# A change to a kernel

A Trainium2 kernel in raw Bass. Each change is traced through the code before it is run; then its result is given, and at the end why.

## The inputs

From the reference program:

~~~python
D_MODEL = 1024
BATCH = 1
SEQ = 256
DEPTH = 2
N_META = 16
D_FF = 2816
NORM_EPS = 1e-6
RET_HEADS = 4
RET_DK = 128
RET_DV = 128
RET_CHUNK = 128
GDN_HEADS = 4
GDN_DK = 128
GDN_DV = 128
GDN_CONV = 4
GDN_CHUNK = 64
GDN_QKV = 2 * GDN_HEADS * GDN_DK + GDN_HEADS * GDN_DV
SWA_HEADS = 8
SWA_KV_HEADS = 2
SWA_DH = 64
SWA_WINDOW = 128
SB_HEADS = 8
SB_DH = 64
ATT_BLOCK = 128
AB_WIDTHS = (RET_HEADS * RET_DK, RET_HEADS * RET_DK, RET_HEADS * RET_DV, RET_HEADS * RET_DV,
             GDN_QKV, GDN_HEADS * GDN_DV, GDN_HEADS, GDN_HEADS)
AB_IN = 2 * RET_HEADS * RET_DK + 2 * RET_HEADS * RET_DV + GDN_QKV + GDN_HEADS * GDN_DV + 2 * GDN_HEADS
AB_OUT = RET_HEADS * RET_DV + GDN_HEADS * GDN_DV
CD_WIDTHS = (SWA_HEADS * SWA_DH, SWA_KV_HEADS * SWA_DH, SWA_KV_HEADS * SWA_DH,
             SB_HEADS * SB_DH, SB_HEADS * SB_DH, SB_HEADS * SB_DH)
CD_IN = SWA_HEADS * SWA_DH + 2 * SWA_KV_HEADS * SWA_DH + 3 * SB_HEADS * SB_DH
_drawn_inputs = setup_inputs
def setup_inputs(seed: int = 0) -> dict:
    key = jax.random.key(seed)
    ks = jax.random.split(key, 16)
    f32 = jnp.float32
    n_even = (DEPTH + 1) // 2
    n_odd = DEPTH // 2
    def dense(k, shape, fan_in):
        return jax.random.normal(k, shape, f32) * fan_in ** -0.5
    x = jax.random.normal(ks[0], (BATCH, SEQ, D_MODEL), f32)
    meta_tokens = jax.random.normal(ks[1], (N_META, D_MODEL), f32)
    norm_gains = 1.0 + 0.01 * jax.random.normal(ks[2], (DEPTH, 6, D_MODEL), f32)
    ffn_w_gate = dense(ks[3], (DEPTH, 2, D_MODEL, D_FF), D_MODEL)
    ffn_w_up = dense(ks[4], (DEPTH, 2, D_MODEL, D_FF), D_MODEL)
    ffn_w_down = dense(ks[5], (DEPTH, 2, D_FF, D_MODEL), D_FF)
    ab_w_in = dense(ks[6], (n_even, D_MODEL, AB_IN), D_MODEL)
    ab_conv_w = dense(ks[7], (n_even, GDN_CONV, GDN_QKV), GDN_CONV)
    ab_a_log = jnp.log(jax.random.uniform(ks[8], (n_even, GDN_HEADS), f32, 1.0, 16.0))
    dt = jnp.exp(jax.random.uniform(ks[9], (n_even, GDN_HEADS), f32, math.log(1e-3), math.log(1e-1)))
    ab_dt_bias = dt + jnp.log(-jnp.expm1(-dt))
    ab_out_norm = 1.0 + 0.01 * jax.random.normal(ks[10], (n_even, GDN_DV), f32)
    ab_w_out = dense(ks[11], (n_even, AB_OUT, D_MODEL), AB_OUT)
    cd_w_in = dense(ks[12], (n_odd, D_MODEL, CD_IN), D_MODEL)
    cd_sinks = jax.random.normal(ks[13], (n_odd, SWA_HEADS), f32)
    cd_w_out = dense(ks[14], (n_odd, CD_OUT, D_MODEL), CD_OUT)
    return {"x": x, "meta_tokens": meta_tokens, "norm_gains": norm_gains,
            "ffn_w_gate": ffn_w_gate, "ffn_w_up": ffn_w_up, "ffn_w_down": ffn_w_down,
            "ab_w_in": ab_w_in, "ab_conv_w": ab_conv_w, "ab_a_log": ab_a_log, "ab_dt_bias": ab_dt_bias,
            "ab_out_norm": ab_out_norm, "ab_w_out": ab_w_out,
            "cd_w_in": cd_w_in, "cd_sinks": cd_sinks, "cd_w_out": cd_w_out}
def setup_inputs(seed=0):
    import zlib
    import numpy as np
    out = dict(_drawn_inputs(seed))
    spreads = {}
    factors = {'ab_out_norm': 8.0, 'cd_sinks': 8.0}
    for name, (base, spread) in spreads.items():
        noise = np.random.default_rng([zlib.crc32(name.encode()), seed]).standard_normal(out[name].shape)
        drawn = base * np.exp(spread * noise) if base else spread * noise
        out[name] = __import__('jax').numpy.asarray(drawn.astype(out[name].dtype))
    for name, factor in factors.items():
        out[name] = (out[name] * factor).astype(out[name].dtype)
    return out
~~~

## The kernel

This version passes the check below. Parts that the changes do not touch are left out, as marked.

~~~python
from contextlib import ExitStack
import concourse.bass as bass
from concourse import mybir
import numpy as np
F32 = mybir.dt.float32
F32R = mybir.dt.float32r
ALU = mybir.AluOpType
ACT = mybir.ActivationFunctionType
AX = mybir.AxisListType
P = 128
N_META = 16
SEQ = 256
T = N_META + SEQ
D = 1024
KD = D // P
FF = 2816
KF = FF // P
EPS = 1e-6
CB = 256
KH = KF // 2
RAW = KH * CB
NRAW = 4
NW = 2
NPAIR = FF // CB
NBLK = D // CB
BANK = 512
LN_HALF = float(np.log(0.5))
LN_QSCALE = float(-0.5 * np.log(128.0))
EXP_SET = "natural_log_exp_and_others"
SILU_SET = "silu_and_others"
AB_IN = 4104
CD_IN = 2304
AB_CHUNKS = AB_IN // CB
CD_CHUNKS = CD_IN // CB
SUBLAYERS = [("ffn", 0), ("ab", 0), ("ffn", 0), ("ffn", 1), ("cd", 1), ("ffn", 1)]
SIZES = {"ffn": 2 * NPAIR + 2 * NBLK, "ab": AB_CHUNKS + NBLK, "cd": CD_CHUNKS + NBLK}
HR = HG = 4
TAIL = 32
TP = 2 * P + TAIL
N_MASKS = 8
UPPER, UPPER32, LOWER, LOWER32, DIAG16, MERGE = 0, 1, 2, 3, 4, 5
TOK = [(0, P), (P, P), (2 * P, T - 2 * P)]
AB_FIRST = {"rq": 0, "rk": 512, "rv": 1024, "rg": 1536, "gq": 2048, "gk": 2560, "gv": 3072, "gz": 3584}
AB_ROLE = [("rq", 0), ("rq", 1), ("rk", 0), ("rk", 1), ("rv", 0), ("rv", 1), ("gk", 0), ("rg", 0),
           ("gk", 1), ("rg", 1), ("gq", 0), ("gz", 0), ("gq", 1), ("gz", 1), ("gv", 0), ("gv", 1)]
AB_CONV = [n for n, (what, _) in enumerate(AB_ROLE) if what in ("gq", "gk", "gv")]
AB_GATES = [n for n, (what, _) in enumerate(AB_ROLE) if what in ("rg", "gz")]
AB_ROT, AB_V = range(0, 4), range(4, 6)
HS, DH = 8, 64
WINDOW = 128
NEG = -1e30
SB_TILES = [(0, 0), (P, P), (T - P, 2 * P)]
SBW = sum(T - q0 for _, q0 in SB_TILES)
CD_ORDER = [3, 5, 4, 6, 2, 0, 1, 7, 8]
# ... lines 55 to 85 left out
class Steps:
    def __init__(self, engine, sem):
        self.engine, self.sem, self.n, self.loop = engine, sem, 0, 0
    def done(self, ins):
        ins.then_inc(self.sem, 1)
        self.n += 1
        self.engine.wait_ge(self.sem, self.n + self.loop)
    def enter(self, i, steps):
        self.loop, self.until = i * steps, self.n + steps
    def leave(self, steps, count):
        assert self.n == self.until
        self.n += steps * (count - 1)
        self.loop = 0
def build(nc, a, c, out):
    ctx = ExitStack()
    place = [nc.sbuf_base + (-nc.sbuf_base) % 64]
    def at(name, shape, dtype, where):
        return nc.alloc_sbuf_tensor_at(name, shape, dtype, offset=where)
    def sb(name, free, dtype=F32, parts=P):
        size = 4
        for n in free:
            size *= n
        t = at(name, [parts, *free], dtype, place[0])
        place[0] += size + (-size) % 64
        return t
    def sem(name):
        return ctx.enter_context(nc.semaphore(name))
    with ctx:
# ... lines 114 to 119 left out
        u_lo = sb("u_lo", [KD, T], F32R)
        ss = sb("ss", [T])
        lnv = sb("lnv", [T])
        rstd = sb("rstd", [2, T])
        ident = sb("ident", [P])
        ones = sb("ones", [P])
        gains = sb("gains", [12 * KD])
        masks = sb("masks", [N_MASKS, P])
# ... lines 128 to 179 left out
        PP = sb("PP", [2, 9, P])
        XX = sb("XX", [2, 9, P])
        R = sb("R", [9, P])
        ktail = sb("ktail", [8, P])
        vnew = sb("vnew", [HG, P])
        S = sb("S", [HG, P])
# ... lines 186 to 189 left out
        O = gv[:, :, :].rearrange("p h t -> p (h t)").rearrange("p (n c) -> p n c", c=P)
# ... lines 191 to 198 left out
        before = sb("before", [SBW])
# ... lines 200 to 211 left out
        ps = ctx.enter_context(nc.psum_tensor("ps", [P, 8, BANK], F32))
# ... lines 213 to 221 left out
        s_lo = sem("lo_split")
# ... lines 223 to 344 left out
        UNITS = 4
        def unit_shape(u):
            return ((8, P), (4, 2 * P), (4, 2 * P), (2, T))[u]
        def unit_scores(u):
            if u == 0:
                return [(4 * z, ps[:, z, :].rearrange("p (n c) -> p n c", c=P)) for z in range(2)]
            n, keys = unit_shape(u)
            return [(0, ps[:, 0:n, 0:keys])]
        def unit_probs(u):
            n, keys = unit_shape(u)
            return probs[:, u % 2, 0:n * keys].rearrange("p (n c) -> p n c", c=keys)
        GROUPS = ((0, 4), (4, 8), (8, 9))
        def blocks(bank, lo_, hi_):
            return ps[:, bank, 0:(hi_ - lo_) * P].rearrange("p (n c) -> p n c", c=P)
        def over(col, shape):
            return col.unsqueeze(2).to_broadcast(shape)
        def mask(n, count):
            return masks[:, n:n + 1, :].to_broadcast([P, count, P])
        subs, n, f = [], 0, 0
        for kind, layer in SUBLAYERS:
            subs.append((kind, n, layer, f))
            n += SIZES[kind]
            f += kind == "ffn"
        n_chunks = n
        def rows(n):
            for kind, b, _, _ in subs:
                if b <= n < b + SIZES[kind]:
                    return KH if kind == "ffn" and n - b >= 2 * NPAIR else KD
        def gain(layer, s, m):
            g = (layer * 6 + s) * KD + m
            return gains[:, g:g + 1]
        def norm_of(k):
            return 2 * (k % 3)
        def sum_bank(kind):
            return {"ffn": 1, "ab": 6, "cd": 7}[kind]
        def tokens(k):
            return slice(N_META if k == len(subs) - 1 else 0, T)
        def out_tokens(k):
            return slice(N_META if k >= len(subs) - 2 else 0, T)
        def rstd_two(slot, tok=slice(0, T)):
            return rstd[:, slot:slot + 1, tok].to_broadcast([P, 2, tok.stop - tok.start])
        def two(b, tok=slice(0, T)):
            return ps[:, b:b + 2, tok]
        def pair_banks(j):
            return 4 - 4 * (j % 2)
        ffn_tokens = [tokens(k) for k, (kind, _, _, _) in enumerate(subs) if kind == "ffn"]
        def block_at(kind, i):
            return {"ffn": (0, 1, 2, 3), "ab": (2, 3, 0, 1), "cd": (0, 2, 1, 3)}[kind][i]
        XB = 2
        @block.sync
        def _(sp):
            sp.dma_start(ident[:, :], c["c_ident"]).then_inc(s_const, 16)
            sp.dma_start(x_tok[:, 0, :], a["x"][0, 0:P, :]).then_inc(s_in, 16)
            sp.dma_start(x_tok[:, 1, :], a["x"][0, P:2 * P, :]).then_inc(s_in, 16)
# ... lines 399 to 401 left out
            def load(n, src, i=0):
                sp.wait_ge(s_lo, n + 1 + i * NRAW)
                dst = raw[:, n % NRAW, 0:rows(n) * CB].rearrange("p (k c) -> p k c", c=CB)
                sp.dma_start(dst, src).then_inc(s_raw[n % NRAW], 16)
            for k, (kind, b, layer, f) in enumerate(subs):
                if kind == "ffn":
                    wg = a["ffn_w_gate"][layer, f % 2].rearrange("(k p) c -> p k c", p=P)
# ... lines 409 to 425 left out
                    for blk in range(NBLK):
                        for half in range(2):
                            load(b + 2 * NPAIR + 2 * blk + half,
                                 wd[:, half * KH:(half + 1) * KH, blk * CB:(blk + 1) * CB])
                if kind == "ab":
                    w_in = a["ab_w_in"][0].rearrange("(k p) c -> p k c", p=P)
                    w_out = a["ab_w_out"][0].rearrange("(k p) c -> p k c", p=P)
# ... lines 433 to 440 left out
                    for i in range(NBLK):
                        c0 = block_at("ab", i) * CB
                        load(b + AB_CHUNKS + i, w_out[:, :, c0:c0 + CB])
                if kind == "cd":
# ... lines 445 to 467 left out
        def _(pool):
            step = Steps(pool, s_pool)
            pool.memset(ones[:, :], 1.0).then_inc(s_ones, 1)
            def scale_y(k):
                pool.wait_ge(s_rstd, 2 * k)
                for g in (2, 3):
                    m, tok = slice(2 * g, 2 * g + 2), out_tokens(k - 1)
                    pool.tensor_tensor(yT[:, m, tok], yT[:, m, tok], rstd_two(0, tok), ALU.mult).then_inc(s_yr, 1)
            for k, (kind, b, _, _) in enumerate(subs):
                if k:
                    scale_y(k)
# ... lines 479 to 486 left out
                pool.tensor_tensor(h_sq[:, 0, 0, :], h_sq[:, 0, 0, :], h_sq[:, 0, 1, :], ALU.add).then_inc(s_hadd, 1)
                if kind == "ab":
                    pool.wait_ge(s_used, NW + b + 1)
                    pool.wait_ge(s_hsum, k + 1)
# ... lines 491 to 507 left out
                if kind == "cd":
# ... lines 509 to 512 left out
                    for x in range(2):
                        pool.wait_ge(s_ae, x + 1)
                        pool.tensor_tensor(zs[x][:, :, :], zs[x][:, :, :],
                                           before[:, :].unsqueeze(1).to_broadcast([P, 4, SBW]), ALU.mult).then_inc(s_am, 1)
            scale_y(len(subs))
        @block.scalar
        def _(act):
            step = Steps(act, s_act)
            def hi(n, i=0):
                if n >= n_chunks:
                    return
                act.wait_ge(s_raw[n % NRAW], 16 * (n // NRAW + 1) + i * 16)
                act.wait_ge(s_used, n + 1 + i * 4)
                act.activation(w_hi[:, n % NW, 0:rows(n) * CB], raw[:, n % NRAW, 0:rows(n) * CB], ACT.Copy)\
                    .then_inc(s_hi, 1)
            def silu(f, j, i=0):
                act.wait_ge(s_gs, NPAIR * f + j + 1 + i * 2)
                g = gates[:, j % 2, :, ffn_tokens[f]]
                act.activation(g, g, ACT.Silu).then_inc(s_silu, 1)
            def hidden_hi(f, j, i=0):
                act.wait_ge(s_prod, 2 + NPAIR * f + j + 1 + i * 2)
                tok = ffn_tokens[f]
                act.activation(hid_hi[:, bass.ds(i * 4 + 2 * j, 2), tok], prod[:, j % 2, :, tok], ACT.Copy)\
                    .then_inc(s_hhi, 1)
            def y_block(k, i, n):
                q, layer, blk = NBLK * k + i, subs[k][2], block_at(subs[k][0], i)
                if q >= 2:
                    act.wait_ge(s_ss, q - 1)
# ... lines 541 to 551 left out
                for m in range(2 * blk + last, 2 * blk + 2):
                    act.activation(yT[:, m, tok], ps[:, m, tok], ACT.Copy, scale=gain(layer, norm_of(k) + 1, m))
            def inverse_root(slot, bank, log_scale, tok=slice(0, T)):
                step.done(act.activation(lnv[:, tok], ps[:, bank, tok], ACT.Ln, bias=EPS, scale=1.0 / D))
                act.activation(rstd[:, slot, tok], lnv[:, tok], ACT.Exp, bias=log_scale, scale=-0.5).then_inc(s_rstd, 1)
            def post_norm(k, kind):
                act.wait_ge(s_ysum, k + 1)
                inverse_root(0, 0, LN_HALF if kind == "ffn" else 0.0, out_tokens(k))
            def pre_norm(k, kind, layer, b):
                for g in range(KD // 2):
                    act.wait_ge(s_h, KD // 2 * k + g + 1)
                    for m in (2 * g, 2 * g + 1):
                        act.activation(u_hi[:, m, :], hT[:, m, :], ACT.Copy, scale=gain(layer, norm_of(k), m))\
                            .then_inc(s_uhi, 1)
                    act.activation(h_sq[:, g, :, :], hT[:, 2 * g:2 * g + 2, :], ACT.Square).then_inc(s_hsq, 1)
                hi(b + 2)
                act.wait_ge(s_hsum, k + 1)
                inverse_root(1, sum_bank(kind), 0.0)
            def split_hi(half):
                act.wait_ge(s_m32, half + 1)
                if half == 0:
                    act.wait_ge(s_used, NW + subs[1][1] + AB_CHUNKS)
                m = slice(4 * (half % 2), 4 * (half % 2) + 4)
                act.activation(u_hi[:, m, :], yT[:, m, :], ACT.Copy).then_inc(s_mhi, 1)
            def out_projection(k, b):
                for blk in range(NBLK):
                    hi(b + blk + 2) if blk < 3 else None
                    y_block(k, blk, b + blk)
            def ab(k, b):
                act.preload_act_table_set(SILU_SET)
                to = {"rg": rg, "gz": gz, "gq": gq, "gk": gk, "gv": gv}
                def l2_square(v, x, m, count):
                    act.wait_ge(s_csilu, (1, 2, 4)[v])
                    act.activation(l2sq[:, 0:count, :], x[:, m:m + count, 0:T], ACT.Square).then_inc(s_l2sq, 1)
                def l2_root(v, count):
                    act.wait_ge(s_l2sum, v + 1)
                    if v:
                        act.wait_ge(s_l2, v)
                    o = ps[:, 0:4, 0:T] if v == 2 else ps[:, 4:6, 0:T]
                    step.done(act.activation(l2r[:, 0:count, :], o, ACT.Ln, bias=EPS))
                    act.activation(l2r[:, 0:count, :], l2r[:, 0:count, :], ACT.Exp, scale=-0.5,
                                   bias=LN_QSCALE if v == 2 else 0.0).then_inc(s_l2r, 1)
                for st in range(AB_CHUNKS + 2):
# ... lines 595 to 690 left out
                def stick_scores(x):
                    act.wait_ge(s_z, x + 1)
                    act.activation(zs[x][:, :, :], ps[:, 4:8, 0:SBW], ACT.Copy, scale=DH ** -0.5).then_inc(s_zc, 1)
                    act.wait_ge(s_zc, x + 1)
                    step.done(act.activation(lb[x][:, :, :], zs[x][:, :, :], ACT.Abs))
                    step.done(act.activation(lb[x][:, :, :], lb[x][:, :, :], ACT.Exp, scale=-1.0))
                def stick_exp(x):
                    act.wait_ge(s_aw, x + 1)
                    act.activation(zs[x][:, :, :], zs[x][:, :, :], ACT.Exp).then_inc(s_ae, 1)
                def stick_out(x):
                    act.wait_ge(s_so, x + 1)
                    act.activation(yT[:, 4 + 2 * x:6 + 2 * x, :], two(2), ACT.Copy).then_inc(s_soc, 1)
                def window_exps(u):
                    n, keys = unit_shape(u)
                    act.wait_ge(s_wm, u + 1)
                    for m in range(n):
                        act.activation(unit_probs(u)[:, m, :], unit_probs(u)[:, m, :], ACT.Exp,
                                       bias=wmx[:, u % 2, 0, m:m + 1], accum_out=wmx[:, u % 2, 2, m:m + 1])
                    act.activation(wmx[:, u % 2, 1, 0:n], wmx[:, u % 2, 3, 0:n], ACT.Exp).then_inc(s_we, 1)
# ... lines 710 to 764 left out
            act.wait_ge(s_gains, 1)
            for k, (kind, b, layer, f) in enumerate(subs):
                hi(b + 1)
                pre_norm(k, kind, layer, b)
                if kind == "ffn":
# ... lines 770 to 788 left out
                    y_block(k, NBLK - 1, b + SIZES[kind] - 1)
                elif kind == "ab":
                    ab(k, b)
                else:
                    cd(k, b)
# ... lines 794 to 798 left out
        def _(dve):
# ... lines 800 to 803 left out
            def lo(n, i=0):
                if n >= n_chunks:
                    return
                if n in [b + 2 for _, b, _, _ in subs]:
                    dve.wait_ge(s_lo, NRAW + n)
                dve.wait_ge(s_hi, n + 1 + i * 4)
                src, dst = raw[:, n % NRAW, 0:rows(n) * CB], w_lo[:, n % NW, 0:rows(n) * CB]
                dve.tensor_tensor(dst, src, w_hi[:, n % NW, 0:rows(n) * CB].bitcast(F32), ALU.subtract)\
                    .then_inc(s_lo, 1)
            def scale_gate(b, f, j, i=0):
                dve.wait_ge(s_used, NW + b + 2 * j + 1 + i * 4)
                dve.wait_ge(s_prod, NPAIR * f + j + 1 + i * 2)
                tok = ffn_tokens[f]
                dve.tensor_tensor(gates[:, j % 2, :, tok], two(pair_banks(j), tok), rstd_two(1, tok), ALU.mult)\
                    .then_inc(s_gs, 1)
            def product(b, f, j, i=0):
                dve.wait_ge(s_used, NW + b + 2 * j + 2 + i * 4)
                dve.wait_ge(s_silu, NPAIR * f + j + 1 + i * 2)
                dve.wait_ge(s_hid, NPAIR * f + j + 1 + i * 2)
                tok = ffn_tokens[f]
                to = prod[:, j % 2, :, tok]
                step.done(dve.tensor_tensor(to, gates[:, j % 2, :, tok], two(pair_banks(j) + 2, tok), ALU.mult))
                dve.tensor_tensor(to, to, rstd_two(1, tok), ALU.mult).then_inc(s_prod, 1)
            def hidden_lo(f, j, i=0):
                dve.wait_ge(s_hhi, NPAIR * f + j + 1 + i * 2)
                to, tok = bass.ds(i * 4 + 2 * j, 2), ffn_tokens[f]
                dve.tensor_tensor(hid_lo[:, to, tok], prod[:, j % 2, :, tok], hid_hi[:, to, tok].bitcast(F32), ALU.subtract)\
                    .then_inc(s_hid, 1)
            def add_squares(k, blk):
                q, tok = NBLK * k + blk, out_tokens(k)
                dve.wait_ge(s_ysq0, k + 1) if blk == NBLK - 1 else dve.wait_ge(s_ysq, q + 1)
                if blk == 0:
                    if k:
                        dve.wait_ge(s_ysum, k)
                    dve.tensor_tensor(ss[:, tok], y_sq[:, q % 2, 0, tok], y_sq[:, q % 2, 1, tok], ALU.add).then_inc(s_ss, 1)
                else:
                    dve.wait_ge(s_ss, q)
                    step.done(dve.tensor_tensor(ss[:, tok], ss[:, tok], y_sq[:, q % 2, 0, tok], ALU.add))
                    dve.wait_ge(s_ysq, q + 1)
                    dve.tensor_tensor(ss[:, tok], ss[:, tok], y_sq[:, q % 2, 1, tok], ALU.add).then_inc(s_ss, 1)
            def update_h(k, g):
                m, tok = slice(2 * g, 2 * g + 2), out_tokens(k - 1)
                if g < 2:
                    step.done(dve.tensor_tensor(yT[:, m, tok], yT[:, m, tok], rstd_two(0, tok), ALU.mult))
                else:
                    dve.wait_ge(s_yr, 2 * k - 3 + g)
                dve.tensor_tensor(hT[:, m, tok], hT[:, m, tok], yT[:, m, tok], ALU.add).then_inc(s_h, 1)
            def input_lo(k, layer, g):
                for m in (2 * g, 2 * g + 1):
                    dve.wait_ge(s_uhi, KD * k + m + 1)
                    dve.scalar_tensor_tensor(u_lo[:, m, :], hT[:, m, :], gain(layer, norm_of(k), m),
                                             u_hi[:, m, :].bitcast(F32), ALU.mult, ALU.subtract).then_inc(s_ulo, 1)
            def make_input(k, kind, layer):
                if k:
                    dve.wait_ge(s_rstd, 2 * k)
                for g in range(KD // 2 + 1):
                    if k and g < KD // 2:
                        update_h(k, g)
                    if g and k < len(subs):
                        input_lo(k, layer, g - 1)
            def split_lo(half):
                dve.wait_ge(s_mhi, half + 1)
                m = slice(4 * (half % 2), 4 * (half % 2) + 4)
                dve.tensor_tensor(u_lo[:, m, :], yT[:, m, :], u_hi[:, m, :].bitcast(F32), ALU.subtract).then_inc(s_mlo, 1)
            def out_projection(k, b):
                for blk in range(NBLK):
                    lo(b + blk + 2) if blk < 3 else None
                    add_squares(k, blk)
            def conv(n):
                q, (what, half) = AB_CONV.index(n), AB_ROLE[n]
                if q:
                    dve.wait_ge(s_conv, q)
                dve.wait_ge(s_used, NW + subs[1][1] + n + 1)
                dve.tensor_tensor(qraw[:, :, :], two(2 * (n % 2)), rstd_two(1), ALU.mult).then_inc(s_cx, 1)
                own = n == AB_CONV[-1]
# ... lines 879 to 883 left out
                for d in range(0 if own else 1, 4):
                    for m in range(2):
# ... lines 886 to 888 left out
                        ins = dve.scalar_tensor_tensor(acc[:, d:T], src[:, 0:T - d], w, acc[:, d:T], ALU.mult, ALU.add) \
                            if d else dve.tensor_scalar(acc, src[:, 0:T], w, None, ALU.mult)
                        if d == 3 and m == 1:
                            ins.then_inc(s_conv, 1)
                        elif m == 1:
                            step.done(ins)
            def ab(k, b):
                sm = [small[:, n, :].rearrange("p (t h) -> p t h", h=HG) for n in range(8)]
                def l2_norm(v, x, m, count):
                    dve.wait_ge(s_l2r, v + 1)
                    dve.tensor_tensor(x[:, m:m + count, 0:T], x[:, m:m + count, 0:T], l2r[:, 0:count, :], ALU.mult)\
                        .then_inc(s_l2, 1)
                for st in range(AB_CHUNKS + 1):
# ... lines 902 to 935 left out
                    if st == 1:
                        dve.wait_ge(s_const, 16 * 8)
                        for m in range(KD):
                            ins = dve.tensor_scalar(w_ba[:, m, :], w_ba[:, m, :], gain(subs[k][2], norm_of(k), m), None,
                                                    ALU.mult)
                        ins.then_inc(s_wba, 1)
# ... lines 942 to 962 left out
                    n = st - 1
                    if 0 <= n < AB_CHUNKS and n not in AB_CONV:
                        what, m = AB_ROLE[n]
                        dst = qraw[:, :, :] if n in AB_ROT else {"rv": rv, "rg": rg, "gz": gz}[what][:, 2 * m:2 * m + 2, :]
# ... lines 967 to 1006 left out
                for g, (lo_, hi_) in enumerate(GROUPS):
# ... lines 1008 to 1010 left out
                    dve.tensor_tensor(XX[:, 1, lo_:hi_, :], PP[:, 1, lo_:hi_, :],
                                      ident[:, :].unsqueeze(1).to_broadcast([P, n, P]), ALU.add).then_inc(s_X0, 1)
                dve.wait_ge(s_kk, 2)
                for g, (lo_, hi_) in enumerate(GROUPS):
# ... lines 1015 to 1025 left out
                for r in range(1, 4):
                    if r == 3:
                        for g, (lo_, hi_) in enumerate(GROUPS):
                            dve.wait_ge(s_P, 6 + g + 1)
                            dve.tensor_tensor(XX[:, 0, lo_:hi_, :], PP[:, 0, lo_:hi_, :],
                                              ident[:, :].unsqueeze(1).to_broadcast([P, hi_ - lo_, P]), ALU.add)\
                                .then_inc(s_IP, 1)
                    for g, (lo_, hi_) in enumerate(GROUPS):
                        dve.wait_ge(s_round, 3 * r + g + 1)
                        src = [blocks(4 * g + 2 + z, lo_, hi_) if g < 2 else
                               ps[:, 6 if r < 3 else 0, z * P:(z + 1) * P].unsqueeze(1) for z in range(2)]
                        if r == 3 and g < 2:
                            dve.tensor_copy(XX[:, 0, lo_:hi_, :], src[0])
                        dve.tensor_tensor(XX[:, 1, lo_:hi_, :], XX[:, 1, lo_:hi_, :], src[1], ALU.add).then_inc(s_X, 1)
# ... lines 1040 to 1083 left out
            def cd(k, b):
                def stick_log_beta(x):
                    dve.wait_ge(s_sp, x + 1)
                    step.done(dve.scalar_tensor_tensor(lb[x][:, :, :], zs[x][:, :, :], 0.0, lb[x][:, :, :],
                                                       ALU.min, ALU.subtract))
                def stick_log_rest(x):
                    dve.wait_ge(s_cdtab, 16 * 7)
                    step.done(dve.tensor_tensor(lm[x][:, :, :], lb[x][:, :, :], zs[x][:, :, :], ALU.subtract))
                    dve.tensor_tensor(lm[x][:, :, :], lm[x][:, :, :],
                                      before[:, :].unsqueeze(1).to_broadcast([P, 4, SBW]), ALU.mult).then_inc(s_lm, 1)
                def stick_exponents(x):
                    dve.wait_ge(s_cum, x + 1)
                    dve.tensor_tensor(zs[x][:, :, :], lb[x][:, :, :], ps[:, 4:8, 0:SBW], ALU.add).then_inc(s_aw, 1)
# ... lines 1097 to 1100 left out
                    neg_max, sink_arg = wmx[:, u % 2, 0, 0:n], wmx[:, u % 2, 3, 0:n]
                    dve.wait_ge(s_ws, u + 1)
                    if u >= 2:
                        dve.wait_ge(s_wt, u - 1)
                    for m0, src in unit_scores(u):
                        w = src.shape[1]
                        ins = dve.scalar_tensor_tensor(unit_probs(u)[:, m0:m0 + w, :], src, DH ** -0.5,
                                                       window[:, t:t + 1, 0:keys].to_broadcast([P, w, keys]),
                                                       ALU.mult, ALU.add)
                    ins.then_inc(s_wst, 1)
                    dve.wait_ge(s_wst, u + 1)
                    step.done(dve.tensor_reduce(neg_max, unit_probs(u), AX.X, ALU.max))
                    step.done(dve.tensor_tensor(neg_max, neg_max, sink, ALU.max))
                    step.done(dve.tensor_tensor(sink_arg, sink, neg_max, ALU.subtract))
                    dve.tensor_scalar(neg_max, neg_max, -1.0, None, ALU.mult).then_inc(s_wm, 1)
                def window_norm(u):
                    n, keys = unit_shape(u)
                    sink_exp, total = wmx[:, u % 2, 1, 0:n], wmx[:, u % 2, 2, 0:n]
                    dve.wait_ge(s_we, u + 1)
                    step.done(dve.tensor_tensor(total, total, sink_exp, ALU.add))
                    step.done(dve.reciprocal(total, total))
                    dve.tensor_tensor(unit_probs(u), unit_probs(u), over(total, [P, n, keys]), ALU.mult).then_inc(s_wp, 1)
                for st in range(1, CD_CHUNKS + 1):
                    if st < CD_CHUNKS:
                        lo(b + st + 1)
                    if st == 1:
                        dve.wait_ge(s_rstd, 2 * k + 1)
                    c_ = CD_ORDER[st - 1]
                    dve.wait_ge(s_used, NW + b + st)
                    bank = 2 * ((st - 1) % 2)
                    if c_ == 2:
                        for head in range(2):
                            src = slice(head * DH, (head + 1) * DH)
                            for half in range(2):
                                dve.tensor_tensor(kdup[half * DH:(half + 1) * DH, head, :], ps[src, bank, 0:T],
                                                  rstd[src, 1, :], ALU.mult)
                        ins = dve.tensor_tensor(cv[:, :], ps[:, bank + 1, 0:T], rstd[:, 1, :], ALU.mult)
                    else:
                        to, m = (cq, c_) if c_ < 2 else ((sbq, sbk, sbv)[(c_ - 3) // 2], (c_ - 3) % 2)
                        ins = dve.tensor_tensor(to[:, 2 * m:2 * m + 2, 0:T], two(bank), rstd_two(1), ALU.mult)
                    ins.then_inc(s_cdc, 1)
                    if st == 4:
                        stick_log_beta(0)
                    if st == 5:
                        stick_log_rest(0)
                    if st == 6:
                        stick_exponents(0)
                        stick_log_beta(1)
                    if st == 7:
                        stick_log_rest(1)
                step.done(dve.tensor_copy(sinks8[:, 0, :].rearrange("p (s a) -> p s a", s=2),
                                          sinks8[:, 1, :].rearrange("p (a s) -> p s a", s=2)))
                window_max(0)
                stick_exponents(1)
                lo(b + CD_CHUNKS + 1)
                for u in range(UNITS):
                    if u + 1 < UNITS:
                        window_max(u + 1)
                    window_norm(u)
                split_lo(2)
                split_lo(3)
                out_projection(k, b + CD_CHUNKS)
            dve.wait_ge(s_gT, 1)
            dve.tensor_copy(gains[:, :], ps[:, 0, 0:12 * KD]).then_inc(s_gains, 1)
            dve.wait_ge(s_cwT, 1)
            dve.tensor_copy(convw[:, :], ps[:, 1, 0:4 * 12]).then_inc(s_cwc, 1)
            dve.wait_ge(s_gains, 1)
            for g in range(2):
                dve.wait_ge(s_xT, 3 * g + 3)
                for t, (n, c0) in ((0, (P, N_META)), (2, (N_META, 0))):
                    src = ps[:, XB + 2 * t + g, 0:4 * n].rearrange("p (m t) -> p m t", m=4)
                    if t:
                        dve.wait_ge(s_xc, g + 1)
                    ins = dve.tensor_copy(hT[:, 4 * g:4 * g + 4, c0:c0 + n], src)
                ins.then_inc(s_h, 2)
            lo(0)
            for k, (kind, b, layer, f) in enumerate(subs):
                make_input(k, kind, layer)
                if kind == "ffn":
                    lo(b + 2)
                    dve.wait_ge(s_rstd, 2 * k + 1)
                    scale_gate(b, f, 0)
                    with dve.Fori(0, (NPAIR - 3) // 2) as i:
                        step.enter(i, 2)
                        for s in (1, 2):
                            lo(b + 2 * s + 1, i)
                            product(b, f, s - 1, i)
                            lo(b + 2 * s + 2, i)
                            scale_gate(b, f, s, i)
                            hidden_lo(f, s - 1, i)
                    step.leave(2, (NPAIR - 3) // 2)
                    for s in range(NPAIR - 2, NPAIR + NBLK):
                        if s == NPAIR:
                            product(b, f, s - 1)
                        lo(b + 2 * s + 1)
                        if s < NPAIR:
                            product(b, f, s - 1)
                        if s > NPAIR:
                            add_squares(k, s - NPAIR - 1)
                        if s == NPAIR:
                            hidden_lo(f, s - 1)
                        lo(b + 2 * s + 2)
                        if s < NPAIR:
                            scale_gate(b, f, s)
                            hidden_lo(f, s - 1)
                    add_squares(k, NBLK - 1)
                elif kind == "ab":
                    ab(k, b)
                else:
                    cd(k, b)
            make_input(len(subs), "none", 0)
            for g in range(2):
                dve.wait_ge(s_oT, 2 * g + 2)
                dve.tensor_copy(o_tok[:, 1, g * BANK:(g + 1) * BANK], ps[:, 4 + g, :]).then_inc(s_oc, 1)
        @block.tensor
        def _(pe):
            pe.sem_inc(s_used, NW)
            def tiles(n, bank, rhs_hi, rhs_lo, i=0, first=True, last=True, final=False, between=None,
                      tok=slice(0, T)):
                pe.wait_ge(s_lo, NRAW + n + 1 + i * 4)
                for m in range(2):
                    for kk in range(rows(n)):
                        w = slice(kk * CB + m * P, kk * CB + m * P + P)
                        wh, wl = w_hi[:, n % NW, w], w_lo[:, n % NW, w]
                        o = ps[:, bank + m, tok]
                        pe.matmul(o, wh, rhs_hi[:, kk, tok], start=first and kk == 0, stop=False)
                        pe.matmul(o, wh, rhs_lo[:, kk, tok], start=False, stop=False)
                        ins = pe.matmul(o, wl, rhs_hi[:, kk, tok], start=False, stop=last and kk == rows(n) - 1)
                    if final and m == 0:
                        ins.then_inc(s_ytile, 1)
                    if between and m == 0:
                        between()
                ins.then_inc(s_used, 1)
            def first_tiles(k, n, bank):
                pe.wait_ge(s_lo, NRAW + n + 1)
                for g in range(KD // 2 + 1):
                    for lo_pass, g_ in ((False, g), (True, g - 1)):
                        if not 0 <= g_ < KD // 2:
                            continue
                        for kk in (2 * g_, 2 * g_ + 1):
                            pe.wait_ge(s_ulo if lo_pass else s_uhi, KD * k + kk + 1)
                            for m in range(2):
                                w = slice(kk * CB + m * P, kk * CB + m * P + P)
                                wh, wl = w_hi[:, n % NW, w], w_lo[:, n % NW, w]
                                tok = tokens(k)
                                o = ps[:, bank + m, tok]
                                if lo_pass:
                                    ins = pe.matmul(o, wh, u_lo[:, kk, tok], start=False, stop=kk == KD - 1,
                                                    skip_group_check=True)
                                else:
                                    pe.matmul(o, wh, u_hi[:, kk, tok], start=kk == 0, stop=False, skip_group_check=True)
                                    pe.matmul(o, wl, u_hi[:, kk, tok], start=False, stop=False, skip_group_check=True)
                ins.then_inc(s_used, 1)
            def pair(b, f, j, i=0):
                pe.wait_ge(s_prod, NPAIR * f + j + 1 + i * 2)
                tiles(b + 2 * j, pair_banks(j), u_hi, u_lo, i, tok=ffn_tokens[f])
                tiles(b + 2 * j + 1, pair_banks(j) + 2, u_hi, u_lo, i, tok=ffn_tokens[f])
            def pre_norm_sum(k, kind):
                o = ps[:, sum_bank(kind), 0:T]
                pe.wait_ge(s_hadd, k + 1)
                pe.matmul(o, ones[:, :], h_sq[:, 0, 0, :], start=True, stop=True).then_inc(s_hsum, 1)
            def post_norm_sum(k):
                pe.wait_ge(s_ss, NBLK * (k + 1))
                tok = out_tokens(k)
                pe.matmul(ps[:, 0, tok], ones[:, :], ss[:, tok], start=True, stop=True).then_inc(s_ysum, 1)
            def half_tile(n, bank, m, half, tok=slice(0, T)):
                for kk in range(4 * half, 4 * half + 4):
                    w = slice(kk * CB + m * P, kk * CB + m * P + P)
                    wh, wl = w_hi[:, n % NW, w], w_lo[:, n % NW, w]
                    for w_, u_ in ((wh, u_hi), (wh, u_lo), (wl, u_hi)):
                        ins = pe.matmul(ps[:, bank + m, tok], w_, u_[:, kk, tok], start=kk == 0 and w_ is wh and u_ is u_hi,
                                        stop=kk == KD - 1 and w_ is wl, skip_group_check=True)
                return ins
            def mm(o, lhsT, rhs, start=True, stop=True):
                return pe.matmul(o, lhsT, rhs, start=start, stop=stop, skip_group_check=True)
            def ab(k, b):
                def feat(x, q):
                    return x[:, q % 4, q // 4 * P:(q // 4 + 1) * P]
                def tails(bank, c0, x, rhs):
                    for h in range(HG):
                        ins = mm(ps[h * TAIL:(h + 1) * TAIL, bank, c0:c0 + P], x[:, h, 2 * P:TP], rhs(h))
                    return ins
                def l2_sum(v, count):
                    pe.wait_ge(s_l2sq, v + 1)
                    for m in range(count):
                        ins = mm(ps[:, m if v == 2 else 4 + m, 0:T], ones[:, :], l2sq[:, m, :])
                    ins.then_inc(s_l2sum, 1)
                for n in range(AB_CHUNKS):
                    if n >= 2:
                        if n - 2 in AB_CONV:
                            pe.wait_ge(s_cx, AB_CONV.index(n - 2) + 1)
                        else:
                            pe.wait_ge(s_evac, n - 1 - sum(x < n - 2 for x in AB_CONV))
                    if n == 0:
                        first_tiles(k, b, 0)
                    else:
                        tiles(b + n, 2 * (n % 2), u_hi, u_lo,
                              between=(lambda: pre_norm_sum(k, "ab")) if n == 1 else None)
                    if n == 1:
                        pe.wait_ge(s_wba, 1)
                        pe.wait_ge(s_rstd, 2 * k + 1)
                        for t, (c0, w) in enumerate(TOK):
                            for h in range(HG if t == 2 else 1):
                                h_ = slice(h * TAIL, h * TAIL + w)
                                for kk in range(KD):
                                    mm(ps[h_, 7, 9 * t:9 * t + 8], hT[:, kk, c0:c0 + w], w_ba[:, kk, :],
                                       kk == 0, kk == KD - 1)
                                ins = mm(ps[h_, 7, 9 * t + 8:9 * t + 9], rstd[:, 1, c0:c0 + w], ident[:, 0:1])
                        ins.then_inc(s_ba, 1)
                    if n - 1 in AB_ROT:
                        pe.wait_ge(s_evac, n)
                        if n > 1:
                            pe.wait_ge(s_rot, n - 1)
                        for m in range(2):
                            ins = mm(ps[:, 4 + m, 0:T], swap[:, :], qraw[:, m, :])
                        ins.then_inc(s_swap, 1)
                    if n == 5:
                        pe.wait_ge(s_rot, 4)
                        pe.wait_ge(s_bac, 1)
                        off = 0
                        for t, (c0, w) in enumerate(TOK):
                            for h in range(HR):
                                ins = mm(ps[0:w, 4 + h, off:off + T - c0], rk[:, h, c0:c0 + w], rq[:, h, c0:T])
                            off += T - c0
                        ins.then_inc(s_score, 1)
                    if n == 6:
                        pe.wait_ge(s_attn, 1)
                        pe.wait_ge(s_evac, 6)
                        for t, (c0, w) in enumerate(TOK):
                            for h in range(HR):
                                ins = pe.transpose(ps[0:w, 4 + t, h * P:(h + 1) * P], rv[:, h, c0:c0 + w], ident[:, :])
                            ins.then_inc(s_rvT, 1)
                    if n == 7:
                        pe.wait_ge(s_rvc, 3)
                        for h in range(HR):
                            off = 0
                            for t, (c0, w) in enumerate(TOK):
                                ins = mm(ps[:, 4 + h, c0:T], rv_tok[0:w, t, h * P:(h + 1) * P],
                                         attn[0:w, h, off:off + T - c0], t == 0, t == 2)
                                off += T - c0
                        ins.then_inc(s_pv, 1)
                    if n == 8:
                        pe.wait_ge(s_ret, 1)
                        for h in range(HR):
                            ins = mm(ps[:, 4 + h, 0:T], ones[:, :], ret[:, h, :])
                        ins.then_inc(s_mean, 1)
                    if n == 9:
                        pe.wait_ge(s_rsq, 1)
                        for h in range(HR):
                            ins = mm(ps[:, 4 + h, 0:T], ones[:, :], attn[:, h, 0:T])
                        ins.then_inc(s_var, 1)
                    if n == 10:
                        pe.wait_ge(s_rrt, 1)
                        l2_sum(0, 2)
                    if n == 14:
                        pe.wait_ge(s_dexp, 3)
                        l2_sum(1, 2)
                    if n == 12:
                        pe.wait_ge(s_l2r, 1)
                        pe.wait_ge(s_g9, 1)
                        mm(ps[:, 7, 0:8], masks[:, UPPER, :], g9[:, 0:8])
                        mm(ps[:, 7, 8:9], masks[:, UPPER32, :], g9[:, 8:9])
                        for q in range(9):
                            ins = mm(ps[:, 4 + q // 4, q % 4 * P:(q % 4 + 1) * P], g9[:, q:q + 1].to_broadcast([P, P]),
                                     masks[:, UPPER if q < 8 else UPPER32, :])
                        ins.then_inc(s_gsum, 1)
                pe.wait_ge(s_l2, 2)
                pe.wait_ge(s_pads, 4)
                pe.wait_ge(s_cx, 5)
                for q in range(8):
                    ins = pe.transpose(ps[:, q // 4, q % 4 * P:(q % 4 + 1) * P], feat(gk, q), ident[:, :])
                ins.then_inc(s_kT, 1)
                for q in range(8):
                    mm(ps[:, 4 + q // 4, q % 4 * P:(q % 4 + 1) * P], feat(gk, q), feat(gk, q))
                tails(7, 0, gk, lambda h: gk[:, :, 2 * P:TP]).then_inc(s_kk, 1)
                pe.wait_ge(s_cx, 6)
                pe.wait_ge(s_ktail, 1)
                l2_sum(2, 4)
                pe.wait_ge(s_A, 1)
                for q in range(9):
                    ins = pe.transpose(ps[:, 4 + q // 4, q % 4 * P:(q % 4 + 1) * P], dN[:, q, :], ident[:, :])
                ins.then_inc(s_AT, 1)
                pe.wait_ge(s_csilu, 6)
                pe.wait_ge(s_l2r, 3)
                for q in range(8):
                    pe.transpose(ps[:, q // 4, q % 4 * P:(q % 4 + 1) * P], feat(gv, q), ident[:, :])
                tails(7, P, gv, lambda h: ident[:, :])
                pe.wait_ge(s_l2, 3)
                for q in range(8):
                    mm(ps[:, 2 + q // 4, q % 4 * P:(q % 4 + 1) * P], feat(gk, q), feat(gq, q))
                tails(7, 0, gk, lambda h: gq[:, :, 2 * P:TP]).then_inc(s_kk, 1)
                for r in range(4):
                    for g, (lo_, hi_) in enumerate(GROUPS):
                        if r == 0:
                            pe.wait_ge(s_X0, g + 1)
                            pe.wait_ge(s_PP0, 1)
                            pe.wait_ge(s_R, 1 + (g > 0))
                            if g == 1:
                                pe.wait_ge(s_X0, 3)
                                pe.wait_ge(s_ATc, 3)
                        else:
# ... lines 1402 to 1404 left out
                        for q in range(lo_, hi_):
                            def o(z):
                                return ps[:, 4 * g + z, (q - lo_) * P:(q - lo_ + 1) * P] if g < 2 else \
                                    ps[:, (2 if z < 2 else 6) if r < 3 else 0, z % 2 * P:(z % 2 + 1) * P]
# ... lines 1409 to 1413 left out
                            if r:
                                ins = mm(o(3), p_, xt)
                        if r == 3 and g < 2:
                            pe.wait_ge(s_IP, g + 1)
                            pe.wait_ge(s_P, 9)
# ... lines 1419 to 1441 left out
                def retention_half(i, m):
                    pe.wait_ge(s_lo, NRAW + b + AB_CHUNKS + i + 1)
                    pe.wait_ge(s_mlo, 1)
                    half_tile(b + AB_CHUNKS + i, 2 * block_at("ab", i), m, 0)
                for t, (lo_, hi_) in enumerate(GROUPS):
                    if t:
# ... lines 1448 to 1465 left out
                    for q in range(lo_, hi_):
                        o = ps[:, 2, (q - lo_) * P:(q - lo_ + 1) * P]
                        if t == 1:
                            mm(o, feat(gq, q), S[:, q - 4, :], True, False)
                        ins = mm(o, dT[:, q, :], vnew[:, q - lo_, :], t == 0, True)
                    if t < 2:
                        for q in range(lo_, hi_):
# ... lines 1473 to 1477 left out
                for q in range(9):
                    ins = pe.transpose(ps[:, (0, 1, 3)[q // 4], q % 4 * P:(q % 4 + 1) * P], O[:, q, :], ident[:, :])
                ins.then_inc(s_ot, 1)
                n = b + AB_CHUNKS
                pe.wait_ge(s_mlo, 2)
                for i in range(2):
                    for m in range(2):
                        ins = half_tile(n + i, 2 * block_at("ab", i), m, 1)
                    ins.then_inc(s_used, 1)
                for i in (2, 3):
                    tiles(n + i, 2 * block_at("ab", i), u_hi, u_lo, final=i == 3)
            def cd(k, b):
                def half(s):
                    return slice(s * DH, (s + 1) * DH)
                offs = [0, T, 2 * T - P]
                def stick_scores(x):
                    pe.wait_ge(s_cdc, 2 * x + 2)
                    if x:
                        pe.wait_ge(s_zc, x)
                    for h in range(4 * x, 4 * x + 4):
                        for j, (k0, q0) in enumerate(SB_TILES):
                            ins = mm(ps[:, 4 + h % 4, offs[j]:offs[j] + T - q0], sbk[half(h % 2), h // 2, k0:k0 + P],
                                     sbq[half(h % 2), h // 2, q0:T])
                    ins.then_inc(s_z, 1)
                def stick_sums(x):
                    pe.wait_ge(s_lm, x + 1)
                    pe.wait_ge(s_aw, 1) if x else pe.wait_ge(s_zc, 2)
                    for h in range(4):
                        for j, (k0, q0) in enumerate(SB_TILES):
                            for i in range(j, 3):
                                q1 = SB_TILES[i][1]
                                ins = mm(ps[:, 4 + h, offs[j] + q1 - q0:offs[j] + T - q0],
                                         masks[:, LOWER, :] if i == j else ones[:, :],
                                         lm[x][:, h, offs[i]:offs[i] + T - q1], i == j, i == 2)
                    ins.then_inc(s_cum, 1)
                def stick_out(x):
                    pe.wait_ge(s_am, x + 1)
                    if x:
                        pe.wait_ge(s_soc, x)
                    for h in range(4 * x, 4 * x + 4):
                        for j, (k0, q0) in enumerate(SB_TILES):
                            ins = mm(ps[half(h % 2), 2 + h // 2 % 2, q0:T], sbv_tok[:, j, h * DH:(h + 1) * DH],
                                     zs[x][:, h % 4, offs[j]:offs[j] + T - q0], j == 0, j == 2)
                    ins.then_inc(s_so, 1)
# ... lines 1522 to 1552 left out
                for t, (c0, n) in enumerate(TOK):
                    pe.transpose(ps[0:n, 4, t * P:(t + 1) * P], cv[:, c0:c0 + n], ident[:, :])
                for t, (k0, _) in enumerate(SB_TILES):
                    for m in range(4):
                        ins = pe.transpose(ps[:, 5 + t, m * P:(m + 1) * P], sbv[:, m, k0:k0 + P], ident[:, :])
                ins.then_inc(s_vT, 1)
                for u in range(UNITS):
# ... lines 1560 to 1564 left out
                    for m in range(n):
                        src = unit_probs(u)[:, m, :]
                        if u == 0:
                            ins = pe.transpose(ps[:, 4 + m // 4, m % 4 * P:(m % 4 + 1) * P], src, ident[:, :])
                        else:
                            for kt in range((keys + P - 1) // P):
                                w = min(P, keys - kt * P)
                                o = ps[0:w, 4 + kt, m * P:(m + 1) * P] if u < 3 else \
                                    ps[0:w, 4 + kt // 2, (2 * (kt % 2) + m) * P:(2 * (kt % 2) + m + 1) * P]
                                ins = pe.transpose(o, src[:, kt * P:kt * P + w], ident[:, :])
                    ins.then_inc(s_wt, 1)
                    if u == 1:
# ... lines 1577 to 1609 left out
            pe.wait_ge(s_in, 80)
            pe.transpose(ps[:, 0, 0:12 * KD], g_tok[:, :], ident[0:12 * KD, 0:12 * KD]).then_inc(s_gT, 1)
            pe.transpose(ps[:, 1, 0:4 * 12], cw_tok[:, :], ident[0:4 * 12, 0:4 * 12]).then_inc(s_cwT, 1)
            for g in range(2):
                for t, n in enumerate((P, P, N_META)):
                    for m in range(4):
                        src = x_tok[0:n, t, (4 * g + m) * P:(4 * g + m + 1) * P]
                        ins = pe.transpose(ps[:, XB + 2 * t + g, m * n:(m + 1) * n], src, ident[0:n, 0:n])
                    ins.then_inc(s_xT, 1)
            pe.wait_ge(s_ones, 1)
            pe.wait_ge(s_cwc, 1)
            pe.wait_ge(s_h, KD // 2)
            for k, (kind, b, layer, f) in enumerate(subs):
                if kind == "ffn":
                    pe.wait_ge(s_prod, NPAIR * f + 1)
# ... lines 1625 to 1633 left out
                    for blk in range(NBLK):
                        for half in range(2):
# ... lines 1636 to 1638 left out
                            tiles(b + 2 * NPAIR + 2 * blk + half, 2 * blk, hid_hi[:, h, :], hid_lo[:, h, :],
                                  first=half == 0, last=half == 1, final=blk == NBLK - 1 and half == 1, tok=tokens(k))
                elif kind == "ab":
                    ab(k, b)
                else:
                    cd(k, b)
                post_norm_sum(k)
            for g in range(2):
                for t in range(2):
                    pe.wait_ge(s_h, KD // 2 * len(subs) + 2 * g + 2)
                    for m in range(4):
                        src = hT[:, 4 * g + m, N_META + t * P:N_META + (t + 1) * P]
                        ins = pe.transpose(ps[:, 2 + 2 * t + g, m * P:(m + 1) * P], src, ident[:, :])
                    ins.then_inc(s_oT, 1)
INPUTS = ["x", "meta_tokens", "norm_gains", "ffn_w_gate", "ffn_w_up", "ffn_w_down", "ab_w_in", "ab_conv_w",
          "ab_a_log", "ab_dt_bias", "ab_out_norm", "ab_w_out", "cd_w_in", "cd_sinks", "cd_w_out"]
def kernel(**inputs):
    import concourse.bacc as bacc
    from concourse.bass_utils import run_bass_kernel_spmd
    nc = bacc.Bacc("TRN2", target_bir_lowering=False, num_devices=1)
    tables = shape_constants()
    arrays = {name: np.ascontiguousarray(inputs[name]) for name in INPUTS} | tables
    aps = {name: nc.dram_tensor(name, v.shape, mybir.dt.from_np(v.dtype), kind="ExternalInput").ap()
           for name, v in arrays.items()}
    out = nc.dram_tensor("out", (1, SEQ, D), F32, kind="ExternalOutput").ap()
    build(nc, aps, {name: aps[name] for name in tables}, out)
    return run_bass_kernel_spmd(nc, [arrays], core_ids=[0]).results[0]["out"]
~~~

## The check

Each version is built for the chip and then run in the instruction-level simulator with its race detector on. The run must end, and the outputs must be finite and agree with the reference within bounds. A version can fail by a data race, a semaphore race, a deadlock, NaN or inf, wrong values, a read of memory that it has not written, or a refusal by the build. The simulator fills memory that was never written with NaN and refuses most reads of bytes that still belong to an earlier tile.

## Change 1, to the kernel above

~~~diff
--- before.py
+++ after.py
@@ -1233,7 +1233,11 @@
                 ins.then_inc(s_used, 1)
             def first_tiles(k, n, bank):
                 pe.wait_ge(s_lo, NRAW + n + 1)
+                if k:
+                    keep_clock(8)
                 for g in range(KD // 2 + 1):
+                    if k and g == 1:
+                        keep_clock(8)
                     for lo_pass, g_ in ((False, g), (True, g - 1)):
                         if not 0 <= g_ < KD // 2:
                             continue
@@ -1263,6 +1267,9 @@
                 pe.wait_ge(s_ss, NBLK * (k + 1))
                 tok = out_tokens(k)
                 pe.matmul(ps[:, 0, tok], ones[:, :], ss[:, tok], start=True, stop=True).then_inc(s_ysum, 1)
+            def keep_clock(count):
+                for _ in range(count):
+                    pe.matmul(ps[:, 3, 0:T], ones[:, :], ss[:, :], start=True, stop=True)
             def half_tile(n, bank, m, half, tok=slice(0, T)):
                 for kk in range(4 * half, 4 * half + 4):
                     w = slice(kk * CB + m * P, kk * CB + m * P + P)
~~~

### Trace

1. The diff, hunk by hunk.
   - `first_tiles`, first insertion: for `k` nonzero, `keep_clock(8)` follows the `s_lo` wait.
   - `first_tiles`, second insertion: for `k` nonzero, `keep_clock(8)` runs again at the top of trip `g == 1`.
   - New `keep_clock`: each call issues `count` matmuls, `ones` stationary and `ss[:, :]` moving, into `ps[:, 3, 0:T]`, with no wait and no increment.

2. Operands. `ones` is [128,128] F32 and `ss` is [128,272] F32, both in SBUF. The output is 272 fp32, 1088 bytes of a 2048-byte bank. Each matmul has start and stop true, so each overwrites. `keep_clock` is a nested function defined before any call runs. These forms match `post_norm_sum`, and its result is finite in the passing run.

3. Are all 272 columns of `ss` written? `out_tokens(k)` is 0:272 for k = 0 to 3 and 16:272 for k = 4, 5. The first call is at k = 1, after `add_squares(0, 0..3)` wrote every column. At k = 5, columns 0:16 still hold finite values from k = 3. No NaN arises there.

4. Can DVE rewrite `ss` under the new reads? The previous write is covered: `post_norm_sum(k-1)` waited `s_ss` at `NBLK * k`, earlier on PE. The next write, `add_squares(k, 0)`, waits `s_ysum` at k, which PE posts before `keep_clock` and so does not cover it. It also waits `s_ysq`, fed by squares of sublayer k's output, which PE produces after these matmuls. The Trainium skill states that matmuls complete in program order, so that chain orders the read.

5. Accumulation state: does the second call disturb the open group? `first_tiles` accumulates in `bank` and `bank + 1`; the ab call passes 0. A start flag clears bits in bank 3 only. In ab, bank 3 is next filled by `tiles(b + 1, 2, ...)`, whose first matmul has start true. The ffn and cd call lines are left out; `pair_banks(0)` is 4.

6. Who reads bank 3 last before the first call? `y_block` ends with `ps[:, m, tok]` copied to `yT` for m in `range(2 * blk + last, 2 * blk + 2)`; this copy carries no increment. `block_at` gives the final block of each sublayer: ffn 3 (banks 6, 7), cd 3 (banks 6, 7), ab 1 (banks 2, 3). So the ab sublayer, k = 1, leaves bank 3 to the very last ACT copy.

7. Trip k = 1, after ffn: bank 3 belonged to block 1, i = 1. ACT copied it before the squares of i = 3, and PE waited for `s_ss` 4, which depends on those later squares. ACT is strict FIFO, so this one is ordered.

8. Trip k = 2, after ab. What has PE waited on before the first `keep_clock`?
   - `post_norm_sum(1)` waits `s_ss` 8. DVE's last increment follows `s_ysq` 8, ACT's squares. The square lines are left out, but the visible copy for m = 3 closes `y_block` with no increment.
   - `s_prod` at `NPAIR * f + 1` = 12, with f = 1, concerns the previous ffn's products, long finished.
   - `s_lo` at NRAW + n + 1, with n the first chunk of k = 2. ACT's `out_projection` issues `hi(b + blk + 2)` at blk = 2, before `y_block` 3, and DVE issues the matching `lo` before `add_squares(1, 2)`. It shows nothing about the final copy.
   ACT's next increments after the copy, in `post_norm`, need `s_ysum` 2 and reach `s_rstd`, on which PE does not wait here in any printed line.

9. Could the final copy still be ordered through `s_ysq`? An increment that follows the copy would have to sit on it or behind it, and the copy is the last statement of `y_block`. The old code was safe because its first matmul waited `s_uhi` at `KD * k + 1`, which ACT raises in `pre_norm`, after the copy. The first `keep_clock(8)` comes ahead of that wait. PE's write to bank 3 and ACT's read of bank 3 are thus unordered at k = 2. Semaphore-guarding PSUM by bank × quadrant is what the Trainium skill demands; here all four quadrants are involved.

10. Remaining places. The second call, at g = 1, follows `s_uhi` waits for kk = 0 and 1, so it lies behind the copy. At k = 3 and k = 5 the final blocks use banks 6 and 7; k = 4 follows ffn likewise. `pre_norm_sum` uses banks 1, 6 and 7, apart from bank 3. No wait or increment count moves, so no deadlock follows.

11. Weighing: the one fault is the ACT copy of `ps[:, 3]` at the end of ab against the first eight matmuls of the next ffn. In time the copy may well finish first, leaving values right, but nothing orders the pair, and the race detector should report it. The left-out ffn lines could hold another wait; none printed does. A data race on PSUM bank 3 is the forecast.

Verdict before the run: it fails with a data race (chance of passing: 8 in 100).

### Result

The version failed with a data race.

~~~text
PsumBankConflict: PSUM bank conflict (core 0): PE WRITE(ps) and the earlier Activation READ(ps) both use PSUM bank 3, partitions 0-31, and nothing orders them: the earlier instruction is Activation instruction #210 and engine PE is only synchronized with Activation instructions through #209.
Prior Instruction I-1023 : ACT Activation out=[dt.float32@yT_53_set+816:[[2176, 128], [1, 272]]] in=[dt.float32@ps_set+1536:[[4096, 128], [1, 272]], 0, dt.float32@gains_61_set+27:[[96, 128], [1, 1]], 0] func=ActivationFunctionType.Copy 
Current Instruction I-5692 :  PE Matmult wait:S[lo_split]>=55 out=[dt.float32@ps_set+1536:[[4096, 128], [1, 272]]] in=[dt.float32@ss_56_set:[[272, 128], [1, 272]], dt.float32@ones_60_set:[[128, 128], [1, 128]]] start_tensor_calc=True stop_tensor_calc=True tile_size=(128, 128) tile_position=(0, 0) 
~~~

## Trying a fix

Steps 8 and 9 found it. `S[lo_split]>=55` is `NRAW + n + 1` with n = 50, k = 2; Activation #210, gain column 27, is the m = 3 copy. A repair needs a settled bank for the first call: `block_at` never gives block 2 last, so bank 5 qualifies without a delaying wait.

~~~diff
--- before.py
+++ after.py
@@ -1235,5 +1235,5 @@
                 pe.wait_ge(s_lo, NRAW + n + 1)
                 if k:
-                    keep_clock(8)
+                    keep_clock(8, 5)
                 for g in range(KD // 2 + 1):
                     if k and g == 1:
@@ -1268,7 +1268,7 @@
                 tok = out_tokens(k)
                 pe.matmul(ps[:, 0, tok], ones[:, :], ss[:, tok], start=True, stop=True).then_inc(s_ysum, 1)
-            def keep_clock(count):
+            def keep_clock(count, bank=3):
                 for _ in range(count):
-                    pe.matmul(ps[:, 3, 0:T], ones[:, :], ss[:, :], start=True, stop=True)
+                    pe.matmul(ps[:, bank, 0:T], ones[:, :], ss[:, :], start=True, stop=True)
             def half_tile(n, bank, m, half, tok=slice(0, T)):
                 for kk in range(4 * half, 4 * half + 4):
~~~

Bank 5 is copied before the final block's squares in every sublayer, and `post_norm_sum` waits for their sum. The later `first_tiles` group, likely in banks 4 and 5 for ffn, starts after these matmuls and overwrites them. The second call keeps bank 3, behind `s_uhi`, clear of that open group. No count changes. The remaining risk is a left-out late reader of bank 5 or a different ffn bank argument; both look unlikely. Chance of passing: 90 in 100.

The patched version passed the check.

The run confirms that, with the first call in bank 5, PE and ACT accesses are ordered in the checked program; the patched version was not run on a chip. The patch cures the fault and gives up nothing: both calls keep eight matmuls, their operands and their places. The claim that bank 5's copies precede the final squares in every sublayer rests partly on left-out `y_block` lines. The ffn call of `first_tiles` is left out too, but `scale_gate(b, f, 0)` reads banks 4 and 5, which bears out the bank assumed for it. Another bank is not the only repair, as the try has it: a wait that covers the last copy, or a place behind the first `s_uhi` wait, would order the call as well, at the price of holding it back.

## Why change 1 failed

The rule is to order PSUM accesses of two engines by bank × quadrant, as the Trainium skill's PSUM page asks. Before the change, the first matmul in `first_tiles` waited on `s_uhi`, which ACT raises in `pre_norm` after the last copy of `y_block`.

On a chip, overlap would raise `PSUM_COLLISION` and mostly spoil the values the copy reads, and a matmul write that landed before the copy would let it read overwritten data; whether the two overlap in time on a chip was not measured.

The trace in hindsight. Steps 6, 8 and 9 decided it, and they hold. Step 8 rested partly on left-out `y_block` and ffn lines; the message's limit at #209 settles that no hidden wait covers the copy. Step 5 left the ffn and cd call banks open, since those calls are left out. The printed DVE readers point to them: `scale_gate(b, f, 0)` reads banks 4 and 5, and the first evacuation in `cd` reads banks 0 and 1. The pass of the patched version shows no conflict with bank 5 for the first call or bank 3 for the second. No second fault was named.

To carry over. When filler matmuls are placed ahead of a kernel's existing waits, check for every preceding sublayer kind which other engines last read or wrote the target PSUM bank, and whether a wait already passed covers each of those last accesses.
